# A change to a kernel

A Trainium2 kernel in raw Bass for eight cores. Each change is traced through the code before it is run; then its result is given, and at the end why.

## The inputs

From the reference program:

~~~python
D_MODEL = 1024
BATCH = 1
SEQ = 1024
DEPTH = 1
N_META = 16
BLOCK_Q = 128
HEAD_DIM = 64
N_HEADS_DIFF = 8
DIFF_V_DIM = 2 * HEAD_DIM
D_QK_DIFF = 2 * N_HEADS_DIFF * HEAD_DIM
D_DIFF = N_HEADS_DIFF * DIFF_V_DIM
N_HEADS_SB = 16
D_SB = N_HEADS_SB * HEAD_DIM
D_FF = 4 * D_MODEL
ROPE_THETA = 10000.0
EPS = 1e-6
IN_SIZES = [D_QK_DIFF, D_QK_DIFF, D_DIFF, D_SB, D_SB, D_SB, D_MODEL, D_MODEL]
D_IN = sum(IN_SIZES)
kernel_name = "hybrid_diffattn_stickbreaking_gated"
_drawn_inputs = setup_inputs
def setup_inputs(seed: int = 0) -> dict:
    key = jax.random.key(seed)
    ks = jax.random.split(key, 16)
    nrm = jax.random.normal
    f32 = jnp.float32
    return {
        "x": nrm(ks[0], (BATCH, SEQ, D_MODEL), f32),
        "meta_tokens": nrm(ks[1], (N_META, D_MODEL), f32),
        "norm_mix_g": 1.0 + 0.02 * nrm(ks[2], (DEPTH, D_MODEL), f32),
        "w_in": nrm(ks[3], (DEPTH, D_MODEL, D_IN), f32) * D_MODEL ** -0.5,
        "lambda_q1": 0.1 * nrm(ks[4], (DEPTH, HEAD_DIM), f32),
        "lambda_k1": 0.1 * nrm(ks[5], (DEPTH, HEAD_DIM), f32),
        "lambda_q2": 0.1 * nrm(ks[6], (DEPTH, HEAD_DIM), f32),
        "lambda_k2": 0.1 * nrm(ks[7], (DEPTH, HEAD_DIM), f32),
        "subln_g": 1.0 + 0.02 * nrm(ks[8], (DEPTH, DIFF_V_DIM), f32),
        "w_out_a": nrm(ks[9], (DEPTH, D_DIFF, D_MODEL), f32) * D_DIFF ** -0.5,
        "w_out_b": nrm(ks[10], (DEPTH, D_SB, D_MODEL), f32) * D_SB ** -0.5,
        "w_out": nrm(ks[11], (DEPTH, D_MODEL, D_MODEL), f32) * D_MODEL ** -0.5,
        "norm_mlp_g": 1.0 + 0.02 * nrm(ks[12], (DEPTH, D_MODEL), f32),
        "w_up": nrm(ks[13], (DEPTH, D_MODEL, D_FF), f32) * D_MODEL ** -0.5,
        "w_down": nrm(ks[14], (DEPTH, D_FF, D_MODEL), f32) * D_FF ** -0.5,
        "norm_final_g": 1.0 + 0.02 * nrm(ks[15], (D_MODEL,), f32),
    }
def setup_inputs(seed=0):
    import zlib
    import numpy as np
    out = dict(_drawn_inputs(seed))
    spreads = {}
    factors = {'norm_mix_g': 3.14,
     'lambda_k1': 4.285,
     'lambda_q2': 4.548,
     'subln_g': 18.262,
     'norm_mlp_g': 10.147,
     'norm_final_g': 22.929}
    for name, (base, spread) in spreads.items():
        noise = np.random.default_rng([zlib.crc32(name.encode()), seed]).standard_normal(out[name].shape)
        drawn = base * np.exp(spread * noise) if base else spread * noise
        out[name] = __import__('jax').numpy.asarray(drawn.astype(out[name].dtype))
    for name, factor in factors.items():
        out[name] = (out[name] * factor).astype(out[name].dtype)
    return out
~~~

## The kernel

This version passes the check below. Parts that the changes do not touch are left out, as marked.

~~~python
from contextlib import ExitStack
import itertools
import math
import numpy as np
import concourse.bass as bass
from concourse import mybir
F32 = mybir.dt.float32
F32R = mybir.dt.float32r
ALU = mybir.AluOpType
ACT = mybir.ActivationFunctionType
AXX = mybir.AxisListType.X
CORES = 8
P = 128
BANK = 512
# ... lines 15 to 20 stand in the diff
HD = 64
UNITS = 8
D_FF = 4 * D
EPS = 1e-6
LAM_INIT = 0.8 - 0.6 * math.exp(-0.3 * 0)
SCALE = 1.0 / math.sqrt(HD)
NEG = -1.0e30
ROPE_THETA = 10000.0
K_CHUNKS = [(0, 352), (352, 344), (696, 344)]
KEY_TILES = SEQ // P + 1
TILE_GROUP = 3
GROUPS = KEY_TILES // TILE_GROUP
SLOT = KT * P
UNIT_SLOTS = 6
S_Q, S_KA, S_KB, S_V = 0, 2, 3, 4
GATE_PRODUCTS = 2 * D // BANK
GATE_SLOTS = 4
FIRST_GATE = UNITS * UNIT_SLOTS
N_SLOTS = FIRST_GATE + GATE_PRODUCTS * GATE_SLOTS
RAW, RING = 3, 4
GATE_RAW = RAW + 2
# ... lines 42 to 46 left out
P_Q, P_KA, P_KB, P_V, PRODUCTS = 0, 1, 4, 7, 16
WIDE = 4 * BANK
RAW2, RING2 = 8, 4
HEADS = ("A0", "A1", "B0", "B1")
SCORE_BUF = {"A0": 0, "A1": 1, "B0": 2, "B1": 1}
REST_BUF = {"B0": 3, "B1": 4}
TURN_BUF = {"A": 0, "B0": 2, "B1": 1}
# ... lines 54 to 108 left out
        for kind, what, g in items:
            yield UNITS, (n, 1), kind, UNITS - 1, what, g
ITEMS = list(pe_items())
TURN_NO = {(w, x, g): n for n, (_, _, k, w, x, g) in enumerate([i for i in ITEMS if i[2] == "turn"])}
PROB_NO = {k: n for n, k in enumerate([k for k in TURN_NO if k[1] != "q"])}
# ... lines 114 to 119 left out
def words(ap):
    return ap.bitcast(F32)
class Scratch:
# ... lines 123 to 131 left out
    def sb(self, name, shape, dt=F32):
        return self.ctx.enter_context(self.nc.sbuf_tensor(name, shape, dt))
    def sem(self, name):
        self.used.append(self.nc.alloc_semaphore(name))
        return self.used[-1]
    def sems(self, name, n):
        return [self.sem(f"{name}{i}") for i in range(n)]
def stage_attend(nc, ps, a, hn_hi, hn_lo, outs, o_ssum, o_gain, cos, sin, ident, wide_raw, wide_loaded):
    with Scratch(nc) as s:
# ... lines 141 to 148 left out
        at = s.sb("at", [P, 2, 2, TILE_GROUP * P], F32R)
# ... lines 150 to 162 left out
        mean_eps, rooted = s.sem("mean_eps"), s.sem("rooted")
        scaled, n_turned = s.sem("scaled"), s.sem("n_turned")
        n_hi_done, n_lo_done = s.sem("n_hi_done"), s.sem("n_lo_done")
        ident_zeroed, ident_made, zeroed = s.sem("ident_zeroed"), s.sem("ident_made"), s.sem("zeroed")
        tables, q_tables, lam_loaded = s.sem("tables"), s.sem("q_tables"), s.sem("lam_loaded")
        lam_step, lam_exp = s.sem("lam_step"), s.sem("lam_exp")
        w_loaded = s.sems("w_loaded", GATE_RAW)
        w_hi_done, w_lo_done, w_used = s.sem("w_hi_done"), s.sem("w_lo_done"), s.sem("w_used")
        q_done, ka_done, kb_done, v_done = s.sem("q_done"), s.sem("ka_done"), s.sem("kb_done"), s.sem("v_done")
        q_copied, ka_copied = s.sem("q_copied"), s.sem("ka_copied")
        q_step, q_roped = s.sem("q_step"), s.sem("q_roped")
        swapped = s.sems("swapped", 2)
        sin_done, cos_done, ka_added = s.sem("sin_done"), s.sem("cos_done"), s.sem("ka_added")
# ... lines 176 to 181 stand in the diff
        turned, t_hi_done, t_lo_done = s.sem("turned"), s.sem("t_hi_done"), s.sem("t_lo_done")
        valued, o_parted, o_summed, o_squared = s.sem("valued"), s.sem("o_parted"), s.sem("o_summed"), s.sem("o_squared")
        b_folded, b_shifted, b_summed = s.sem("b_folded"), s.sem("b_shifted"), s.sem("b_summed")
        gate_done, gate_copied = s.sem("gate_done"), s.sem("gate_copied")
        S_BANKS, T_BANK, O_BANK = (4, 5, 6), 3, 7
        N_BANKS = ((6, 7), (4, 5))
        norm_tiles = ["meta"] + list(range(SEQ // P)) + ["q"]
        x_bufs = [mask[:, 0:D], att[:, 0, 0:D], att[:, 1, 0:D], att[:, 2, 0:D], att[:, 3, 0:D], outs[:, 0, :], outs[:, 1, :],
# ... lines 190 to 195 stand in the diff
            t = norm_tiles[n]
            c0, m = norm_place(t)
            return ((hq_hi, hq_lo) if t == "q" else (hn_hi, hn_lo))[low][:, half * 4:half * 4 + 4, c0:c0 + m]
        def product_no(u, p):
            return PRODUCT_NO[u, p]
        def slot_no(u, i):
            return UNIT_SLOTS * u + (i if u else FIRST_SLOTS[i])
        def raw(n):
            at, before = (n % RAW, 0) if n < FIRST_GATE else ((n - FIRST_GATE) % GATE_RAW, FIRST_GATE)
# ... lines 205 to 207 left out
        def slot_used(n):
# ... lines 209 to 214 left out
            return {S_Q: (w_used, 2 * u + 1 if u else 2), S_Q + 1: (q_done, u + 1), S_KA: (ka_done, 3 * u + 3), S_KB: (kb_done, 3 * u + 3),
                    S_V: (w_used, 2 * u + 2 if u else 1), S_V + 1: (v_done, KEY_TILES * (u + 1))}[i]
        def head_a(x):
# ... lines 218 to 223 stand in the diff
            return w_lo[:, slot % RING, k * n:(k + 1) * n]
        with nc.Block() as block:
            @block.sync
            def _(sp):
                def load_x(n):
                    t = norm_tiles[n]
                    src = a["x_rows"] if t == "q" else a["meta_tokens"] if t == "meta" else a["x"][t * P:(t + 1) * P, :]
                    sp.dma_start(x_bufs[n][0:norm_place(t)[1], :], src).then_inc(x_loaded[n], 16)
                def load_w(n):
                    if n >= N_SLOTS:
                        return
                    if n == FIRST_GATE + RAW:
                        sp.wait_ge(ka_lo_done, 3 * UNITS)
# ... lines 237 to 264 left out
                for u in range(UNITS):
                    first = UNIT_SLOTS * u
# ... lines 267 to 280 left out
            def _(pe):
                def turn_tokens(n):
                    m = norm_place(norm_tiles[n])[1]
                    pe.wait_ge(scaled, n + 1)
                    for half in range(2):
                        if n >= 2:
                            pe.wait_ge(n_lo_done, 2 * (n - 2) + half + 1)
                        for x in range(4):
                            kt = half * 4 + x
                            mm = pe.transpose(ps[:, N_BANKS[n % 2][half], x * P:x * P + m],
                                              x_bufs[n][0:m, kt * P:(kt + 1) * P], ident[0:m, 0:m])
                        mm.then_inc(n_turned, 1)
                def wait_bank(u, p):
                    no = product_no(u, p) - 3
# ... lines 295 to 307 left out
                def queries(u, half):
                    out = ps[:, product_no(u, P_Q) % 3, 0:2 * P]
                    slot = slot_no(u, S_Q) + half
                    pe.wait_ge(w_lo_done, slot + 1)
                    for k in range(4 * half, 4 * half + 4):
# ... lines 313 to 315 left out
                        mm = pe.matmul(out, x_hi, hi(slot, k % 4, 2 * P), start=False, stop=(k == KT - 1))
                    mm.then_inc(q_done if half else w_used, 1)
                def gate_slot(n):
# ... lines 319 to 321 left out
                    out, slot = ps[:, product_no(UNITS, g) % 3, :], FIRST_GATE + n
                    pe.wait_ge(w_lo_done, slot + 1)
                    for j in range(2):
# ... lines 325 to 328 left out
                        mm = pe.matmul(out, x_hi, hi(slot, j, BANK), start=False, stop=(k == KT - 1))
                    mm.then_inc(gate_done if i == GATE_SLOTS - 1 else w_used, 1)
                def keys(u, b, c, half):
                    k0, n = K_CHUNKS[c]
                    slot = slot_no(u, (S_KA, S_KB)[b])
                    out = ps[:, product_no(u, (P_KA, P_KB)[b] + c) % 3, 0:n]
                    if c == 0:
                        pe.wait_ge(w_lo_done, slot + 1)
                    for k in range(4 * half, 4 * half + 4):
                        x_hi, x_lo = hn_hi[:, k, k0:k0 + n], hn_lo[:, k, k0:k0 + n]
                        pe.matmul(out, lo(slot, k, P), x_hi, start=(k == 0), stop=False)
                        pe.matmul(out, hi(slot, k, P), x_lo, start=False, stop=False)
                        mm = pe.matmul(out, hi(slot, k, P), x_hi, start=False, stop=(k == KT - 1))
                    if half:
# ... lines 343 to 353 stand in the diff
                        mm = pe.matmul(out, x_hi, hi(slot, k % 4, 2 * P), start=False, stop=(k == KT - 1))
                    if half:
                        mm.then_inc(v_done, 1)
                    elif t == KEY_TILES - 1:
                        mm.then_inc(w_used, 1)
# ... lines 359 to 373 left out
                def scores(u, head):
                    b, h = HEADS.index(head) // 2, HEADS.index(head) % 2
                    no = len(HEADS) * u + HEADS.index(head)
# ... lines 377 to 389 left out
                def turn(u, what, g):
                    no = TURN_NO[u, what, g]
                    if no:
                        pe.wait_ge(t_lo_done, no)
                    if what == "q":
                        pe.wait_ge(q_roped, u + 1)
                        for n in range(len(HEADS)):
                            mm = pe.transpose(ps[:, T_BANK, n * P:(n + 1) * P], q_twice[:, n, :, :].rearrange("p x c -> p (x c)"), ident[:, :])
# ... lines 398 to 403 left out
                    for x in range(TILE_GROUP):
                        k0 = key_col(g * TILE_GROUP + x)
                        mm = pe.transpose(ps[:, T_BANK, x * P:(x + 1) * P], att[:, TURN_BUF[what], k0:k0 + P], ident[:, :])
                    mm.then_inc(turned, 1)
                def weigh(u, what, g):
# ... lines 409 to 417 left out
                    for x in range(TILE_GROUP):
                        t, q = g * TILE_GROUP + x, slice(x * P, (x + 1) * P)
                        if what == "A":
                            out, val = ps[:, O_BANK, 0:2 * P], v[:, t, 0:2, :, :].rearrange("p h x c -> p (h x c)")
                            pe.matmul(out, at[:, ring, 1, q], val, start=(t == 0), stop=False)
                            mm = pe.matmul(out, at[:, ring, 0, q], val, start=False, stop=(t == KEY_TILES - 1))
# ... lines 424 to 440 left out
                for u in range(UNITS + 1):
                    for p, half in itertools.product(range(PRODUCTS if u else P_V), range(2)):
# ... lines 443 to 446 left out
                        while item is not None and item[:2] == (u, (p, half)):
                            _, _, kind, unit, what, g = item
# ... lines 449 to 456 left out
            def _(act):
# ... lines 458 to 499 left out
                def keys_a_high(u, c):
# ... lines 501 to 504 left out
                    act.activation(k_stack[0][0][0:HD, k0:k0 + n], rope[0:HD, j % 2, 0:n], ACT.Copy)
                    act.activation(k_stack[0][1][HD:P, k0:k0 + n], rope[HD:P, j % 2, 0:n], ACT.Copy).then_inc(ka_hi_done, 1)
                def keys_b_high(u, c):
                    j, (k0, n) = 3 * u + c, K_CHUNKS[c]
                    act.wait_ge(kb_done, j + 1)
                    if u:
                        act.wait_ge(scored, 3 * len(HEADS) * u)
# ... lines 512 to 525 stand in the diff
                    if what == "q":
                        if u:
                            act.wait_ge(scored, 3 * len(HEADS) * u)
                        act.activation(qt_hi[:, :], ps[:, T_BANK, :], ACT.Copy).then_inc(t_hi_done, 1)
                        return
                    no = PROB_NO[u, what, g]
                    if no >= 2:
                        act.wait_ge(valued, no - 1)
                    act.activation(at[:, no % 2, 0, :], ps[:, T_BANK, 0:TILE_GROUP * P], ACT.Copy).then_inc(t_hi_done, 1)
# ... lines 535 to 546 left out
                def shift_b(u, h):
                    whole, low = fold_place(h)
                    act.wait_ge(b_folded, 2 * u + h + 1)
                    if u:
                        act.wait_ge(b_summed, 2 * (u - 1) + h + 1)
                    act.activation(low, whole[HD:P, :], ACT.Copy).then_inc(b_shifted, 1)
                def out_part(u):
                    act.wait_ge(b_folded, 2 * u + 2)
                    act.wait_ge(q_roped, min(u + 2, UNITS))
                    if u:
                        act.wait_ge(o_summed, u)
                    act.activation(o_part[:, 0, :].rearrange("p (h c) -> p h c", c=HD), head_a(1), ACT.Copy, scale=z_inv[:, 0:1]).then_inc(o_parted, 1)
# ... lines 559 to 574 left out
                for n in range(len(norm_tiles)):
                    tokens_high(n)
                    for slot in SPLITS_BEHIND.get(n, ()):
                        split(slot)
                    if n + 2 < len(norm_tiles):
                        square(n + 2)
                    if n >= 2:
                        values_high(0, n - 2)
                values_high(0, KEY_TILES - 1)
# ... lines 584 to 589 stand in the diff
                copy_keys(0, 1)
                keys_a_high(0, 0)
                split(slot_no(1, S_Q))
# ... lines 593 to 624 left out
                split(slot_no(2, S_Q))
                turned_high(0, "B0", 2)
# ... lines 627 to 632 stand in the diff
                split(slot_no(2, S_Q + 1))
                values_high(1, 2)
                out_part(0)
                shift_b(0, 1)
# ... lines 637 to 640 left out
                for u in range(2, UNITS):
                    w, first = u - 1, UNIT_SLOTS * u
# ... lines 643 to 656 left out
                    split(first + UNIT_SLOTS)
# ... lines 658 to 662 left out
                    shift_b(w, 0)
                    turned_high(w, "B1", 1)
# ... lines 665 to 674 stand in the diff
                    out_square(w)
                    values_phase(u)
                w, first = UNITS - 1, FIRST_GATE
                turned_high(w, "A", 2)
                split(first + 2)
                split(first + 3)
                for n in range(N_SLOTS - FIRST_GATE):
                    for kind, what, group in GATE_ITEMS.get(n, []):
                        if kind == "turn":
# ... lines 684 to 695 left out
            def _(dve):
                def scale(n):
# ... lines 698 to 717 left out
                def add_sin(u, c):
# ... lines 719 to 721 left out
                    dve.tensor_tensor(rope[:, j % 2, 0:n], rope[:, j % 2, 0:n], rope[:, 2 + j % 2, 0:n], ALU.add).then_inc(ka_added, 1)
                def stack_low(b, src, k0, n):
                    for h in range(2):
                        own, other = slice(h * HD, (h + 1) * HD), slice((1 - h) * HD, (2 - h) * HD)
                        stack = k_stack[b][h]
                        last = dve.tensor_tensor(stack[other, k0:k0 + n], src[own, :], stack[own, k0:k0 + n], ALU.subtract)
                    return last
                def keys_a_low(u, c):
                    j, (k0, n) = 3 * u + c, K_CHUNKS[c]
                    dve.wait_ge(ka_hi_done, j + 1)
                    stack_low(0, rope[:, j % 2, 0:n], k0, n).then_inc(ka_lo_done, 1)
                def keys_b_low(u, c):
# ... lines 734 to 743 stand in the diff
                    if what == "q":
                        dve.tensor_tensor(qt_lo[:, :], ps[:, T_BANK, :], qt_hi[:, :], ALU.subtract).then_inc(t_lo_done, 1)
                        return
                    ring = PROB_NO[u, what, g] % 2
                    dve.tensor_tensor(at[:, ring, 1, :], ps[:, T_BANK, 0:TILE_GROUP * P], at[:, ring, 0, :], ALU.subtract).then_inc(t_lo_done, 1)
                def add_mask(u, head):
                    no, strict = len(HEADS) * u + HEADS.index(head), int(head[0] == "B")
# ... lines 751 to 776 left out
                def scan(u, head):
                    no = 2 * u + (0 if head == "B0" else 1)
# ... lines 779 to 785 left out
                def fold_b(u, h):
                    whole, _ = fold_place(h)
                    dve.wait_ge(valued, VALUE_NO[u, f"B{h}", GROUPS - 1] + 1)
                    if u:
                        dve.wait_ge(b_shifted, 2 * (u - 1) + h + 1)
                        dve.wait_ge(b_summed, 2 * (u - 1) + h + 1)
                    dve.tensor_reduce(whole, ps[:, O_BANK, 2 * P:4 * P].rearrange("p (x c) -> p c x", x=2), AXX, ALU.add).then_inc(b_folded, 1)
# ... lines 793 to 810 left out
                    turned_low(u, "A", 1)
                    values_low(u, 8)
# ... lines 813 to 818 stand in the diff
                    if n:
                        tokens_low(n - 1)
                        for slot in SPLITS_BEHIND.get(n - 1, ()):
                            split(slot)
# ... lines 823 to 825 left out
                for t in (KEY_TILES - 2, KEY_TILES - 1):
# ... lines 827 to 888 left out
                split(slot_no(2, S_Q))
                turned_low(0, "B0", 2)
# ... lines 891 to 896 stand in the diff
                turned_low(0, "B1", 2)
                values_low(1, 1)
                row_max(1, 0)
                split(slot_no(2, S_Q + 1))
                fold_b(0, 1)
# ... lines 902 to 904 left out
                for u in range(2, UNITS):
                    w, first = u - 1, UNIT_SLOTS * u
# ... lines 907 to 916 left out
                    split(first + S_V + 1)
# ... lines 918 to 920 left out
                    add_sin(u, 1)
                    split(first + UNIT_SLOTS)
# ... lines 923 to 932 stand in the diff
                    keys_b_low(u, 2)
# ... lines 934 to 939 stand in the diff
                    fold_b(w, 1)
                    out_sum(w)
                    sum_b(w, 1)
                    values_phase(u)
                w, first = UNITS - 1, FIRST_GATE
                turned_low(w, "A", 2)
                split(first + 2)
                split(first + 3)
                for n in range(N_SLOTS - FIRST_GATE):
                    if n == 7:
                        fold_b(w, 0)
                    for kind, what, group in GATE_ITEMS.get(n, []):
                        if kind == "turn":
# ... lines 953 to 964 left out
            def _(pool):
                def rstd(n):
# ... lines 967 to 1017 left out
def stage_finish(nc, ps, a, outs, o_ssum, o_gain, gates, ident, wide_raw, w_loaded, out, stored):
    FC = D_FF // BANK
    def halves(x, g):
        return [("half", x, g, 0), ("half", x, g, 1)]
# ... lines 1022 to 1034 stand in the diff
    product_no = {t[:2]: n for n, t in enumerate([t for t in using if t[0] != "dn" and t[2] == 0])}
    N = len(using)
    ROWS_OF = {"ub": "ob", "ua": "oa", "wo": "m", "up": "hm"}
    T_BANKS, D_BANKS = (4, 5), (6, 7)
    with Scratch(nc) as s:
        w_hi, w_lo = s.sb("f_hi", [P, RING2, WIDE], F32R), s.sb("f_lo", [P, RING2, WIDE], F32R)
        x_rows, gain, last_gain = s.sb("f_x", [P, D]), s.sb("f_gain", [P, D]), s.sb("f_last_gain", [P, D])
        o_mean, o_root, o_rstd = s.sb("f_o_mean", [P, UNITS]), s.sb("f_o_root", [P, UNITS]), s.sb("f_o_rstd", [P, UNITS])
        merged = s.sb("f_merged", [P, D])
        y = merged
        ssum, rstd = s.sb("f_ssum", [P, 2]), s.sb("f_rstd", [P, 2])
        relu, r = s.sb("f_relu", [P, 2, BANK]), s.sb("f_r", [P, 2, BANK])
        gated = r[:, 0, :]
        wide = {x: [s.sb(f"f_{x}t{i}", [P, n * P], F32R) for i in range(2)] for x, n in (("oa", KT), ("ob", KT), ("r", KT))}
        wide["m"], wide["hm"] = wide["ob"], wide["oa"]
        w_hi_done, w_lo_done, w_used = s.sem("f_w_hi_done"), s.sem("f_w_lo_done"), s.sem("f_w_used")
        x_loaded, gains_loaded = s.sem("f_x_loaded"), s.sem("f_gains_loaded")
        o_meaned, o_rooted, o_inverted = s.sem("f_o_meaned"), s.sem("f_o_rooted"), s.sem("f_o_inverted")
        o_normed = s.sem("f_o_normed")
        ob_hi_done, ob_lo_done = s.sem("f_ob_hi_done"), s.sem("f_ob_lo_done")
        turned, hi_done, lo_done = s.sem("f_turned"), s.sem("f_hi_done"), s.sem("f_lo_done")
        done, emptied = s.sem("f_done"), s.sem("f_emptied")
        merged_done, added, relued = s.sem("f_merged_done"), s.sem("f_added"), s.sem("f_relued")
        squared, meaned, rooted, inverted, normed = (s.sem("f_squared"), s.sem("f_meaned"), s.sem("f_rooted"),
                                                     s.sem("f_inverted"), s.sem("f_normed"))
        source = {"oa": outs[:, 0, :], "m": merged[:, :], "hm": y[:, :]}
        slot_used, count = [], 0
        def splits_behind(at):
            if at + 1 < len(steps) and steps[at + 1][0] == "turn":
                return []
# ... lines 1065 to 1075 stand in the diff
            return w_lo[:, n % RING2, :]
        def split_done(n):
            return w_lo_done, n + 1
        def turned_rows(x, g, i):
            c = g % 2 * BANK
            return wide[x][i][:, c:c + BANK]
        with nc.Block() as block:
            @block.sync
            def _(sp):
                def load_w(n):
                    sp.wait_ge(*split_done(n - RAW2))
                    sp.dma_start(wide_raw(n), a["w_rows"][n]).then_inc(w_loaded[n % RAW2], 16)
                sp.dma_start(x_rows[:, :], a["x_rows"]).then_inc(x_loaded, 16)
                sp.dma_start(gain[:, :], a["norm_mlp_g"].broadcast_to([P, D])).then_inc(gains_loaded, 16)
                sp.dma_start(last_gain[:, :], a["norm_final_g"].broadcast_to([P, D])).then_inc(gains_loaded, 16)
                for n in range(RAW2, N):
# ... lines 1092 to 1098 stand in the diff
            def _(pe):
                def turn(x, g):
                    no = turn_no[x, g]
                    if no >= 2:
                        pe.wait_ge(lo_done, no - 1)
                    if x == "oa":
                        pe.wait_ge(o_normed, 1)
# ... lines 1106 to 1119 stand in the diff
                        bank, rows, tiles = ps[:, D_BANKS[i], :], "r", g
                        first, last = g == 0, g == FC - 1
                    else:
                        bank, rows, tiles = ps[:, product_no[x, g] % 4, :], ROWS_OF[x], i
                        first, last = i == 0, i == 1
                        if first and product_no[x, g] >= 4:
# ... lines 1126 to 1148 stand in the diff
                    if n >= N:
                        return
                    act.wait_ge(w_loaded[n % RAW2], 16 * (n // RAW2 + 1))
                    if n >= RING2:
                        act.wait_ge(*slot_used[n - RING2])
                    act.activation(high_part(n), wide_raw(n), ACT.Copy).then_inc(w_hi_done, 1)
                def high(x, g):
                    no, dst = turn_no[x, g], turned_rows(x, g, 0)
                    act.wait_ge(turned, no + 1)
                    if x == "m":
                        act.wait_ge(done, product_no["ub", 1] + 1)
                    if x == "hm":
                        act.wait_ge(done, product_no["ua", 1] + 1)
                    if x == "r" and g >= 2:
                        act.wait_ge(*slot_used[slot_of["dn", g - 2, 1]])
                    if x == "oa":
                        act.activation(dst, ps[:, T_BANKS[no % 2], :], ACT.Copy, scale=o_gain[:, 0:1]).then_inc(hi_done, 1)
                    else:
                        act.activation(dst, ps[:, T_BANKS[no % 2], :], ACT.Copy).then_inc(hi_done, 1)
                def row_norm(n):
                    act.wait_ge(added, 2 * n + 2)
                    junk = ps[:, 6 - 6 * n:8 - 6 * n, :].rearrange("p b c -> p (b c)")
# ... lines 1171 to 1176 stand in the diff
                    no = product_no["up", f]
# ... lines 1178 to 1184 stand in the diff
                    ob_high(g)
                    split(g)
                act.wait_ge(o_meaned, 1)
                act.activation(o_root[:, :], o_mean[:, :], ACT.Sqrt).then_inc(o_rooted, 1)
# ... lines 1189 to 1203 stand in the diff
                    if n >= N:
                        return
                    dve.wait_ge(w_hi_done, n + 1)
                    dve.tensor_tensor(low_part(n), wide_raw(n), high_part(n), ALU.subtract).then_inc(w_lo_done, 1)
                def low(x, g):
                    no, dst, hi = turn_no[x, g], turned_rows(x, g, 1), turned_rows(x, g, 0)
                    dve.wait_ge(hi_done, no + 1)
                    if x == "oa":
                        dve.scalar_tensor_tensor(out=dst, in0=ps[:, T_BANKS[no % 2], :], scalar=o_gain[:, 0:1], in1=hi,
                                                 op0=ALU.mult, op1=ALU.subtract).then_inc(lo_done, 1)
                    else:
                        dve.tensor_tensor(dst, ps[:, T_BANKS[no % 2], :], hi, ALU.subtract).then_inc(lo_done, 1)
                def empty(x, g):
                    no = product_no[x, g]
                    bank, c = ps[:, no % 4, :], slice(g * BANK, (g + 1) * BANK)
                    dve.wait_ge(done, no + 1)
                    if x == "ub":
                        dve.tensor_tensor(merged[:, c], bank, gates[1][:, c], ALU.mult).then_inc(emptied, 1)
                    elif x == "ua":
                        if g:
                            dve.wait_ge(merged_done, 1)
                        dve.tensor_tensor(gated[:, :], bank, gates[0][:, c], ALU.mult).then_inc(emptied, 1)
                        dve.wait_ge(emptied, no + 1)
                        dve.tensor_tensor(merged[:, c], merged[:, c], gated[:, :], ALU.add).then_inc(merged_done, 1)
                    elif x == "wo":
                        if g == 0:
                            dve.wait_ge(x_loaded, 16)
# ... lines 1231 to 1248 stand in the diff
                dve.tensor_scalar(o_mean[:, :], o_ssum[:, :], 1.0 / P, EPS, ALU.mult, ALU.add).then_inc(o_meaned, 1)
                def ob_low(g):
                    dve.wait_ge(ob_hi_done, g + 1)
                    dve.tensor_tensor(turned_rows("ob", g, 1), outs[:, 1, g * BANK:(g + 1) * BANK], turned_rows("ob", g, 0),
# ... lines 1253 to 1257 left out
                dve.reciprocal(o_rstd[:, :], o_root[:, :]).then_inc(o_inverted, 1)
                dve.wait_ge(o_inverted, 1)
                oa = outs[:, 0, :].rearrange("p (h c) -> p h c", c=P)
                dve.tensor_tensor(oa, oa, o_rstd[:, :].unsqueeze(2).broadcast_to([P, UNITS, P]), ALU.mult).then_inc(o_normed, 1)
# ... lines 1262 to 1283 stand in the diff
    with ExitStack() as keep:
        ps = keep.enter_context(nc.psum_tensor("banks", [P, 8, BANK], F32))
        ident = keep.enter_context(nc.sbuf_tensor("ident", [P, P], F32))
# ... lines 1287 to 1289 left out
        outs = keep.enter_context(nc.sbuf_tensor("outs", [P, 2, D], F32))
        cos, sin = (keep.enter_context(nc.sbuf_tensor(x, [P, L], F32)) for x in ("cos", "sin"))
        with ExitStack() as first:
            hn_hi, hn_lo = (first.enter_context(nc.sbuf_tensor(x, [P, KT, L], F32R)) for x in ("hn_hi", "hn_lo"))
# ... lines 1294 to 1304 left out
def unit_slots(w_in):
    w = w_in.reshape(KT, P, 8, UNITS, P)
    qa, ka, va, qb, kb, vb, ga, gb = range(8)
    slots = []
    for u in range(UNITS):
# ... lines 1310 to 1313 left out
        slots += [both[i].transpose(1, 0, 2).reshape(P, SLOT) for i in range(2)]
    for g in range(GATE_PRODUCTS):
        wide = w_in[:, ga * D + g * BANK:ga * D + (g + 1) * BANK].reshape(GATE_SLOTS, 2, P, BANK)
        slots += [wide[i].transpose(1, 0, 2).reshape(P, SLOT) for i in range(GATE_SLOTS)]
    return np.ascontiguousarray(np.stack(slots))
def row_slots(w_out_a, w_out_b, w_out, w_up, w_down):
    def wide(w, k0, c0):
        return w[k0 * P:(k0 + 4) * P, c0:c0 + BANK].reshape(4, P, BANK).transpose(1, 0, 2).reshape(P, WIDE)
    def product(w, c):
# ... lines 1323 to 1331 stand in the diff
    import concourse.bacc as _bacc
    from concourse.bass_utils import run_bass_kernel_spmd as _run
# ... lines 1334 to 1360 left out
~~~

## The check

Each version is built for the chip and then run in the instruction-level simulator with its race detector on. The run must end, and the outputs must be finite and agree with the reference within bounds. A version can fail by a data race, a semaphore race, a deadlock, NaN or inf, wrong values, a read of memory that it has not written, or a refusal by the build. The simulator fills memory that was never written with NaN and refuses most reads of bytes that still belong to an earlier tile.

## Change 1, to the kernel above

~~~diff
--- before.py
+++ after.py
@@ -15,6 +15,7 @@
 D = 1024
 KT = D // P
 META = 16
+LOW_AT = 32
 SEQ = 1024
 L = META + SEQ
 ROWS = SEQ // CORES
@@ -176,6 +177,7 @@
         ka_hi_done, ka_lo_done = s.sem("ka_hi_done"), s.sem("ka_lo_done")
         kb_hi_done, kb_lo_done = s.sem("kb_hi_done"), s.sem("kb_lo_done")
         v_hi_done, v_lo_done = s.sem("v_hi_done"), s.sem("v_lo_done")
+        meta_stacked, meta_shifted, meta_summed = s.sem("meta_stacked"), s.sem("meta_shifted"), s.sem("meta_summed")
         scored, masked, maxed, shifted = s.sem("scored"), s.sem("masked"), s.sem("maxed"), s.sem("shifted")
         exped, z_inverted, z_coefed, mixed = s.sem("exped"), s.sem("z_inverted"), s.sem("z_coefed"), s.sem("mixed")
         split_b, scanned, taken = s.sem("split_b"), s.sem("scanned"), s.sem("taken")
@@ -190,6 +192,8 @@
                   cos[:, 0:D], sin[:, 0:D], att[:, 4, 0:D]]
         gain = rope[:, :, :].rearrange("p a c -> p (a c)")[:, 0:D]
         junk = s.sb("junk", [P, D])
+        meta_stack = s.sb("meta_stack", [P, KT, LOW_AT + META], F32R)
+        meta_low, meta_sum = junk[0:META, 0:2 * P], junk[0:META, 2 * P:4 * P]
         def norm_place(t):
             return (0, ROWS) if t == "q" else (0, META) if t == "meta" else (META + t * P, P)
         def normed(n, low, half):
@@ -218,6 +222,8 @@
             return ps[:, O_BANK, 0:2 * P].rearrange("p (h x c) -> p h x c", h=2, x=2)[:, :, x, :]
         def fold_place(h):
             return junk[:, (2 * h) * P:(2 * h + 1) * P], junk[0:HD, (2 * h + 1) * P:(2 * h + 2) * P]
+        def value_sums(u, t):
+            return meta_sum if u and t == 0 else ps[0:META if t == 0 else P, product_no(u, P_V + t) % 3, 0:2 * P]
         def hi(slot, k, n):
             return w_hi[:, slot % RING, k * n:(k + 1) * n]
         def lo(slot, k, n):
@@ -343,11 +349,18 @@
                         mm.then_inc((ka_done, kb_done)[b], 1)
                 def values(u, t, half):
                     k0, m = key_col(t), META if t == 0 else P
-                    out = ps[0:m, product_no(u, P_V + t) % 3, 0:2 * P]
+                    out = ps[0:LOW_AT + META if u and t == 0 else m, product_no(u, P_V + t) % 3, 0:2 * P]
                     slot = slot_no(u, S_V) + half
                     if t == 0:
                         pe.wait_ge(w_lo_done, slot + 1)
+                    if u == 1 and t == 0 and half == 0:
+                        pe.wait_ge(meta_stacked, 2)
                     for k in range(4 * half, 4 * half + 4):
+                        if u and t == 0:
+                            x = meta_stack[:, k, :]
+                            pe.matmul(out, x, lo(slot, k % 4, 2 * P), start=(k == 0), stop=False)
+                            mm = pe.matmul(out, x, hi(slot, k % 4, 2 * P), start=False, stop=(k == KT - 1))
+                            continue
                         x_hi, x_lo = hn_hi[:, k, k0:k0 + m], hn_lo[:, k, k0:k0 + m]
                         pe.matmul(out, x_hi, lo(slot, k % 4, 2 * P), start=(k == 0), stop=False)
                         pe.matmul(out, x_lo, hi(slot, k % 4, 2 * P), start=False, stop=False)
@@ -512,14 +525,21 @@
                     bank = ps[:, product_no(u, P_KB + c) % 3, 0:n]
                     act.activation(k_stack[1][0][0:HD, k0:k0 + n], bank[0:HD, :], ACT.Copy)
                     act.activation(k_stack[1][1][HD:P, k0:k0 + n], bank[HD:P, :], ACT.Copy).then_inc(kb_hi_done, 1)
+                def meta_shift(u):
+                    act.wait_ge(v_done, KEY_TILES * u + 1)
+                    if u > 1:
+                        act.wait_ge(meta_summed, u - 1)
+                    act.activation(meta_low, ps[LOW_AT:LOW_AT + META, product_no(u, P_V) % 3, 0:2 * P], ACT.Copy).then_inc(meta_shifted, 1)
                 def values_high(u, t):
                     m = META if t == 0 else P
+                    if u and t == 0:
+                        act.wait_ge(meta_summed, u)
                     act.wait_ge(v_done, KEY_TILES * u + t + 1)
                     if u:
                         act.wait_ge(valued, 3 * GROUPS * u - GROUPS + 1 + t // TILE_GROUP)
                     else:
                         act.wait_ge(zeroed, 3)
-                    act.activation(v[0:m, t, :, 0, :], ps[0:m, product_no(u, P_V + t) % 3, 0:2 * P].rearrange("p (b c) -> p b c", c=HD),
+                    act.activation(v[0:m, t, :, 0, :], value_sums(u, t).rearrange("p (b c) -> p b c", c=HD),
                                    ACT.Copy).then_inc(v_hi_done, 1)
                 def turned_high(u, what, g):
                     act.wait_ge(turned, TURN_NO[u, what, g] + 1)
@@ -584,6 +604,9 @@
                 split(slot_no(0, S_KA))
                 copy_queries(0)
                 split(slot_no(0, S_KB))
+                act.wait_ge(zeroed, 4)
+                act.activation(meta_stack[:, :, 0:META], hn_hi[:, :, 0:META], ACT.Copy).then_inc(meta_stacked, 1)
+                act.activation(meta_stack[:, :, LOW_AT:LOW_AT + META], hn_lo[:, :, 0:META], ACT.Copy).then_inc(meta_stacked, 1)
                 act.wait_ge(lam_step, 4)
                 act.activation(lam_s[:, 2:4], lam_s[:, 0:2], ACT.Exp).then_inc(lam_exp, 1)
                 copy_keys(0, 0)
@@ -627,6 +650,7 @@
                 turned_high(0, "B1", 0)
                 turned_high(0, "B1", 1)
                 shift_b(0, 0)
+                meta_shift(1)
                 values_high(1, 0)
                 values_high(1, 1)
                 turned_high(0, "B1", 2)
@@ -665,10 +689,11 @@
                     keys_b_high(u, 2)
                     turned_high(w, "B1", 2)
                     split(first + UNIT_SLOTS + 1)
+                    meta_shift(u)
+                    out_part(w)
+                    shift_b(w, 1)
                     values_high(u, 0)
                     values_high(u, 1)
-                    out_part(w)
-                    shift_b(w, 1)
                     exp(u, 0)
                     values_high(u, 2)
                     values_high(u, 3)
@@ -734,10 +759,16 @@
                     j, (k0, n) = 3 * u + c, K_CHUNKS[c]
                     dve.wait_ge(kb_hi_done, j + 1)
                     stack_low(1, ps[:, product_no(u, P_KB + c) % 3, 0:n], k0, n).then_inc(kb_lo_done, 1)
+                def meta_add(u):
+                    dve.wait_ge(meta_shifted, u)
+                    if u > 1:
+                        dve.wait_ge(v_hi_done, KEY_TILES * (u - 1) + 1)
+                        dve.wait_ge(v_lo_done, KEY_TILES * (u - 1) + 1)
+                    dve.tensor_tensor(meta_sum, ps[0:META, product_no(u, P_V) % 3, 0:2 * P], meta_low, ALU.add).then_inc(meta_summed, 1)
                 def values_low(u, t):
                     m = META if t == 0 else P
                     dve.wait_ge(v_hi_done, KEY_TILES * u + t + 1)
-                    dve.tensor_tensor(v[0:m, t, :, 1, :], ps[0:m, product_no(u, P_V + t) % 3, 0:2 * P].rearrange("p (b c) -> p b c", c=HD),
+                    dve.tensor_tensor(v[0:m, t, :, 1, :], value_sums(u, t).rearrange("p (b c) -> p b c", c=HD),
                                       v[0:m, t, :, 0, :], ALU.subtract).then_inc(v_lo_done, 1)
                 def turned_low(u, what, g):
                     dve.wait_ge(t_hi_done, TURN_NO[u, what, g] + 1)
@@ -813,6 +844,7 @@
                 dve.memset(ones[:, :], 1.0).then_inc(zeroed, 1)
                 dve.memset(words(v[:, 0, :, :, :].rearrange("p h x c -> p (h x c)")), 0.0).then_inc(zeroed, 1)
                 dve.memset(minus_half[:, :], -0.5).then_inc(zeroed, 1)
+                dve.memset(words(meta_stack[:, :, :].rearrange("p k c -> p (k c)")), 0.0).then_inc(zeroed, 1)
                 dve.wait_ge(g_loaded, 16)
                 for n in range(len(norm_tiles)):
                     scale(n)
@@ -891,6 +923,7 @@
                 turned_low(0, "B1", 0)
                 fold_b(0, 0)
                 turned_low(0, "B1", 1)
+                meta_add(1)
                 values_low(1, 0)
                 sum_b(0, 0)
                 add_mask(1, "A0")
@@ -923,10 +956,10 @@
                     times_cos(u, 2)
                     keys_a_low(u, 1)
                     turned_low(w, "B1", 0)
+                    fold_b(w, 0)
                     add_sin(u, 2)
                     keys_b_low(u, 0)
                     keys_a_low(u, 2)
-                    fold_b(w, 0)
                     keys_b_low(u, 1)
                     sum_b(w, 0)
                     turned_low(w, "B1", 1)
@@ -934,6 +967,7 @@
                     turned_low(w, "B1", 2)
                     split(first + UNIT_SLOTS + 1)
                     add_mask(u, "A0")
+                    meta_add(u)
                     row_max(u, 0)
                     values_low(u, 0)
                     values_low(u, 1)
@@ -1022,13 +1056,15 @@
     def turn_of(x, g):
         return [("turn", x, g, 0)]
     steps = halves("ub", 0) + turn_of("oa", 0) + turn_of("oa", 1) + halves("ub", 1) + halves("ua", 0)
-    steps += [("half", "ua", 1, 0)] + turn_of("m", 0) + [("half", "ua", 1, 1), ("half", "wo", 0, 0), ("half", "wo", 1, 0)] + turn_of("m", 1)
-    steps += [("half", "wo", 0, 1), ("half", "wo", 1, 1)] + turn_of("hm", 0) + turn_of("hm", 1) + halves("up", 0)
-    steps += [("half", "up", 1, 0)] + turn_of("r", 0) + [("half", "up", 1, 1)]
+    steps += [("half", "ua", 1, 0)] + turn_of("m", 0) + [("half", "ua", 1, 1), ("half", "wo", 0, 0)] + turn_of("m", 1)
+    steps += [("half", "wo", 1, 0), ("half", "wo", 0, 1), ("front", "wo", 1, 1)] + turn_of("hm", 0) + [("half", "wo", 1, 1)]
+    steps += [("front", "up", 0, 0)] + turn_of("hm", 1) + [("half", "up", 0, 0), ("half", "up", 1, 0), ("half", "up", 0, 1), ("half", "up", 1, 1)]
+    steps += [("half", "up", 2, 0)] + turn_of("r", 0) + [("half", "up", 2, 1)]
     for f in range(1, FC):
-        steps += halves("up", f) if f > 1 else []
+        steps += halves("up", f + 1) if 1 < f < FC - 1 else []
         steps += [("half", "dn", f - 1, 0)] + turn_of("r", f) + [("half", "dn", f - 1, 1)]
     steps += halves("dn", FC - 1)
+    fronts = {t[1:] for t in steps if t[0] == "front"}
     turn_no = {t[1:3]: n for n, t in enumerate([t for t in steps if t[0] == "turn"])}
     using = [t[1:] for t in steps if t[0] == "half"]
     slot_of = {t: n for n, t in enumerate(using)}
@@ -1065,11 +1101,15 @@
             first = at
             while steps[first][0] == "turn":
                 first -= 1
+            if steps[first][0] == "front":
+                return []
             return [slot_of[steps[first][1:]] + RING2]
         for x, g, i in using:
             last = x != "dn" and i == 1
             count += not last
             slot_used.append((done, product_no[x, g] + 1) if last else (w_used, count))
+        wo = slot_of["wo", 0, 0] + RING2
+        LOW_SPLITS = {("wo", 1, 0): (), ("wo", 0, 1): (wo + 1,), ("wo", 1, 1): (wo + 2,), ("up", 0, 0): (wo + 3, wo + 4)}
         def high_part(n):
             return w_hi[:, n % RING2, :]
         def low_part(n):
@@ -1092,7 +1132,7 @@
                     load_w(n)
                 for half in range(2):
                     c = slice(half * BANK, (half + 1) * BANK)
-                    sp.wait_ge(normed, half + 2)
+                    sp.wait_ge(normed, half + 3)
                     sp.dma_start(out[:, c], y[:, c]).then_inc(stored, 16)
                 sp.wait_ge(stored, 32)
             @block.tensor
@@ -1106,14 +1146,14 @@
                     elif x == "m":
                         pe.wait_ge(merged_done, g + 1)
                     elif x == "hm":
-                        pe.wait_ge(normed, 1)
+                        pe.wait_ge(normed, g + 1)
                     elif x == "r":
                         pe.wait_ge(emptied, product_no["up", g] + 1)
                     src = r[:, g % 2, :] if x == "r" else source[x][:, g * BANK:(g + 1) * BANK]
                     for i in range(4):
                         mm = pe.transpose(ps[:, T_BANKS[no % 2], i * P:(i + 1) * P], src[:, i * P:(i + 1) * P], ident[:, :])
                     mm.then_inc(turned, 1)
-                def half(x, g, i):
+                def half(x, g, i, tiles4):
                     slot = slot_of[x, g, i]
                     ring = slot % RING2
                     if x == "dn":
@@ -1126,23 +1166,26 @@
                             pe.wait_ge(emptied, product_no[x, g] - 3)
                     if x == "ub" and g == 0:
                         pe.wait_ge(ob_lo_done, tiles + 1)
-                    elif g == 0 or x == "dn":
+                    elif g == 0 or x == "dn" or rows == "hm":
                         pe.wait_ge(lo_done, turn_no[rows, tiles] + 1)
                     if slot == slot_of["dn", 0, 0]:
                         pe.wait_ge(squared, 1)
                     pe.wait_ge(*split_done(slot))
                     x_hi, x_lo = turned_rows(rows, tiles, 0), turned_rows(rows, tiles, 1)
-                    for k in range(4):
+                    for k in tiles4:
                         kc, wc = slice(k * P, (k + 1) * P), slice(k * BANK, (k + 1) * BANK)
                         pe.matmul(bank, x_hi[:, kc], w_lo[:, ring, wc], start=(first and k == 0), stop=False)
                         pe.matmul(bank, x_lo[:, kc], w_hi[:, ring, wc], start=False, stop=False)
                         mm = pe.matmul(bank, x_hi[:, kc], w_hi[:, ring, wc], start=False, stop=(last and k == 3))
-                    mm.then_inc(slot_used[slot][0], 1)
+                    if tiles4[-1] == 3:
+                        mm.then_inc(slot_used[slot][0], 1)
                 for kind, x, g, i in steps:
                     if kind == "turn":
                         turn(x, g)
+                    elif kind == "front":
+                        half(x, g, i, (0, 1))
                     else:
-                        half(x, g, i)
+                        half(x, g, i, (2, 3) if (x, g, i) in fronts else (0, 1, 2, 3))
             @block.scalar
             def _(act):
                 def split(n):
@@ -1171,6 +1214,7 @@
                     if n:
                         act.wait_ge(emptied, len(product_no))
                     act.activation(junk, x_rows[:, :], ACT.Square, accum_out=ssum[:, n:n + 1]).then_inc(squared, 1)
+                def row_root(n):
                     act.wait_ge(meaned, n + 1)
                     act.activation(rstd[:, n:n + 1], ssum[:, n:n + 1], ACT.Sqrt).then_inc(rooted, 1)
                 def rectify(f):
@@ -1178,7 +1222,9 @@
                     act.wait_ge(done, no + 1)
                     if f >= 2:
                         act.wait_ge(emptied, no - 1)
-                    act.activation(relu[:, f % 2, :], ps[:, no % 4, :], ACT.Relu).then_inc(relued, 1)
+                    if f == 0:
+                        act.wait_ge(inverted, 1)
+                    act.activation(relu[:, f % 2, :], ps[:, no % 4, :], ACT.Relu, scale=rstd[:, 0:1]).then_inc(relued, 1)
                 def ob_high(g):
                     act.activation(turned_rows("ob", g, 0), outs[:, 1, g * BANK:(g + 1) * BANK], ACT.Copy).then_inc(ob_hi_done, 1)
                 for g in range(2):
@@ -1189,15 +1235,18 @@
                 for n in range(2, RING2):
                     split(n)
                 for at, (kind, x, g, i) in enumerate(steps):
+                    if kind == "front":
+                        continue
                     if kind == "turn":
-                        if x == "hm" and g == 0:
+                        high(x, g)
+                        if x == "hm" and g == 1:
                             row_norm(0)
-                        high(x, g)
                     elif x == "up" and i == 1:
                         rectify(g)
                     for n in splits_behind(at):
                         split(n)
                 row_norm(1)
+                row_root(1)
             @block.vector
             def _(dve):
                 def split(n):
@@ -1231,18 +1280,20 @@
                         dve.tensor_tensor(x_rows[:, c], bank, x_rows[:, c], ALU.add).then_inc(emptied, 1)
                         dve.wait_ge(emptied, no + 1)
                         dve.sem_inc(added, 1)
+                        if g == 0:
+                            dve.wait_ge(gains_loaded, 32)
+                        dve.tensor_tensor(y[:, c], x_rows[:, c], gain[:, c], ALU.mult).then_inc(normed, 1)
                     else:
                         dve.wait_ge(relued, g + 1)
                         if g >= 2:
                             dve.wait_ge(turned, turn_no["r", g - 2] + 1)
                         dve.scalar_tensor_tensor(out=r[:, g % 2, :], in0=bank, scalar=0.0, in1=relu[:, g % 2, :],
                                                  op0=ALU.max, op1=ALU.mult).then_inc(emptied, 1)
-                def row_rstd(n):
+                def row_mean(n):
                     dve.wait_ge(squared, n + 1)
                     dve.tensor_scalar(ssum[:, n:n + 1], ssum[:, n:n + 1], 1.0 / D, EPS, ALU.mult, ALU.add).then_inc(meaned, 1)
-                    dve.wait_ge(rooted, n + 1)
-                    dve.reciprocal(rstd[:, n:n + 1], rstd[:, n:n + 1]).then_inc(inverted, 1)
-                    dve.wait_ge(inverted, n + 1)
+                def row_inverse(n, of):
+                    dve.reciprocal(rstd[:, n:n + 1], of[:, n:n + 1]).then_inc(inverted, 1)
                 def row_scale(n, row_gain, c):
                     dve.scalar_tensor_tensor(out=y[:, c], in0=x_rows[:, c], scalar=rstd[:, n:n + 1], in1=row_gain[:, c],
                                              op0=ALU.mult, op1=ALU.mult).then_inc(normed, 1)
@@ -1262,22 +1313,27 @@
                 for n in range(2, RING2):
                     split(n)
                 for at, (kind, x, g, i) in enumerate(steps):
+                    if kind == "front":
+                        continue
                     if kind == "turn":
-                        if x == "hm" and g == 0:
-                            dve.wait_ge(gains_loaded, 32)
-                            row_rstd(0)
-                            row_scale(0, gain, slice(0, D))
                         low(x, g)
+                        if x == "hm" and g == 1:
+                            row_mean(0)
+                            dve.wait_ge(meaned, 1)
+                            row_inverse(0, ssum)
                     elif x != "dn" and i == 1:
                         empty(x, g)
-                    for n in splits_behind(at):
+                    for n in LOW_SPLITS[steps[at][1:]] if kind == "half" and steps[at][1:] in LOW_SPLITS else splits_behind(at):
                         split(n)
                 for half in range(2):
                     c = slice(half * BANK, (half + 1) * BANK)
                     dve.wait_ge(*slot_used[N - 2 + half])
-                    dve.wait_ge(normed, 1)
+                    dve.wait_ge(normed, 2)
                     dve.tensor_tensor(x_rows[:, c], ps[:, D_BANKS[half], :], x_rows[:, c], ALU.add).then_inc(added, 1)
-                row_rstd(1)
+                row_mean(1)
+                dve.wait_ge(rooted, 1)
+                row_inverse(1, rstd)
+                dve.wait_ge(inverted, 2)
                 for half in range(2):
                     row_scale(1, last_gain, slice(half * BANK, (half + 1) * BANK))
 def build(nc, a, out):
@@ -1323,9 +1379,9 @@
         return [wide(w, k0, c * BANK) for k0 in (0, 4)]
     slots = [x for w in (w_out_b, w_out_a) for c in range(2) for x in product(w, c)]
     slots += [wide(w_out, k0, c * BANK) for k0 in (0, 4) for c in range(2)]
-    slots += product(w_up, 0)
+    slots += [wide(w_up, k0, c * BANK) for k0 in (0, 4) for c in range(2)] + product(w_up, 2)
     for f in range(D_FF // BANK):
-        slots += product(w_up, f + 1) if f + 1 < D_FF // BANK else []
+        slots += product(w_up, f + 2) if 0 < f < D_FF // BANK - 2 else []
         slots += [wide(w_down, 4 * f, c * BANK) for c in range(2)]
     return np.ascontiguousarray(np.stack(slots))
 def kernel(**inputs):
~~~

### Trace

1. The diff, hunk by hunk.
- `LOW_AT = 32`; semaphores `meta_stacked`, `meta_shifted`, `meta_summed`.
- New SBUF `meta_stack` [128, 8, 48]; `meta_low` and `meta_sum` are views of `junk[0:16]`, columns 0:256 and 256:512. `value_sums` picks `meta_sum` for tile 0 of units 1 to 7.
- PE `values`: tile 0 of a later unit becomes two matmuls per k over `meta_stack`, output rows 0:48.
- ACT: `meta_shift`, a wait in `values_high`, two copies into `meta_stack`, a call for unit 1, and in the unit loop `meta_shift(u)` with `out_part(w)` and `shift_b(w, 1)` now in front of `values_high(u, 0)`.
- DVE: `meta_add`, a memset, calls for unit 1 and in the loop; `fold_b(w, 0)` moves earlier.
- `stage_finish`: new step order with "front" halves, `LOW_SPLITS`, `normed` counts, root and inverse split, the scale moved into `rectify`, and `row_slots` reordered.

2. `meta_stack` contents. The DVE memset zeroes all 48 columns per k and makes the fourth `zeroed` increment; ACT waits `zeroed` 4, then writes columns 0:16 and 32:48, two increments. PE waits `meta_stacked` 2 before unit 1's tile-0 value products. Are the meta columns of `hn_lo` complete when ACT copies them? ACT has already issued `values_high(0, KEY_TILES - 1)`, which waits `v_done` 9, and PE's tile-0 products of unit 0 consumed those columns. The 16 middle columns stay zero. This closes. The growth is 8·48·4 = 1536 bytes per partition; the total cannot be formed, because most allocations are left out.

3. Arithmetic of the stacked product. Output rows 0:16 get hn_hi·(w_lo + w_hi), rows 32:48 get hn_lo·(w_lo + w_hi). The old form omitted hn_lo·w_lo, so the sum is no worse. `meta_shift` reads PSUM partitions 32:48 and writes SBUF partitions 0:16. `meta_add` has one PSUM and one SBUF input, both starting at partition 0, within the PSUM limit the Trainium skill gives for VectorE. Legal.

4. Does `meta_low` overwrite live data for unit 1? `fold_place(0)` is `junk[:, 0:128]` and `junk[0:64, 128:256]`, which covers `meta_low` exactly.
- ACT: `shift_b(0, 0)`, then `meta_shift(1)`, `values_high(1, 0)`.
- DVE: `fold_b(0, 0)`, `turned_low(0, "B1", 1)`, `meta_add(1)`, `values_low(1, 0)`, then `sum_b(0, 0)`.
`meta_add(1)` waits `meta_shifted` 1, so `sum_b(0, 0)` comes after the overwrite. The body of `sum_b` is left out. However, `shift_b` and `fold_b` both wait `b_summed` before rewriting their fold buffers, which indicates that `sum_b` is their last reader. Sixteen rows of head B0 in unit 0 would then be lost. The accesses are ordered through semaphores, so this would be wrong values rather than a race.

5. The same question for u = 2 (w = 1). DVE runs `sum_b(1, 0)` before `turned_low(1, "B1", 1)`. PE's next turn waits `t_lo_done`, and ACT's `turned_high(1, "B1", 2)` waits `turned` before `meta_shift(2)`. The overwrite therefore follows the sum. This closes for the loop.

6. Does the moved `out_part(w)` on ACT still have its producer in time? Its first line is `act.wait_ge(b_folded, 2 * u + 2)`, called with w. Only `fold_b` increments `b_folded` in the printed code: (0,0) gives 1, (0,1) gives 2, (1,0) gives 3, (1,1) gives 4. For u = 2, `out_part(1)` waits for 4, which is `fold_b(1, 1)`.

ACT order in the loop after the change: `turned_high(w, "B1", 2)`, a split, `meta_shift(u)`, `out_part(w)`, `shift_b(w, 1)`, `values_high(u, 0)`.

DVE order in the loop: `turned_low(w, "B1", 2)`, a split, `add_mask(u, "A0")`, `meta_add(u)`, `row_max(u, 0)`, `values_low(u, 0)`, `values_low(u, 1)`, then `fold_b(w, 1)`. The hunk covers old lines 934 to 939, and the line printed next is `fold_b(w, 1)`, so nothing stands between.

7. The cycle in numbers, u = 2. `values_low(2, 0)` begins with `dve.wait_ge(v_hi_done, KEY_TILES * u + t + 1)`, which is 19. Units 0 and 1 give at most 18. The 19th increment belongs to `values_high(2, 0)` on ACT. ACT cannot reach it until `out_part(1)` sees `b_folded` 4. The 4th increment comes from `fold_b(1, 1)`, which DVE reaches only after `values_low(2, 0)`. Each engine waits for an instruction behind the other's blocked wait.

Could anything else raise either count? `values_high` for u = 2 cannot run early, since one ACT stream issues it in program order, and `b_folded` has no other printed increment. PE cannot release it either: neither blocked wait is on a PE semaphore. Before the change `values_high(u, 0)` and `values_high(u, 1)` stood ahead of `out_part(w)`, so DVE passed both `values_low` calls and reached the fold. The cycle is closed and independent of timing.

8. Does unit 1 stop sooner? ACT runs `values_high(1, 0)`, `values_high(1, 1)`, `turned_high(0, "B1", 2)`, a split and `values_high(1, 2)` before `out_part(0)`. DVE needs at most that split before `fold_b(0, 1)`. `meta_shift(1)` waits `v_done` 10, tile 0 of unit 1, and `shift_b(0, 0)` ahead of it waits `b_folded` 1, which DVE has already issued. No cycle there.

9. `meta_sum` against `fold_place(1)`: `meta_add(2)` follows `sum_b(0, 1)` on DVE, and `fold_b(1, 1)` follows `values_low(2, 0)`, which has waited for ACT's read of `meta_sum`. No race is met before the stop. This very protection puts the fold after the values and so supplies one arm of the cycle.

10. `stage_finish`, briefly. The new slot order is wo (0,0), (1,0), (0,1), (1,1), the same interleaving for up 0 and 1, then up 2, dn 0, up 3, dn 1 and so on; `row_slots` emits exactly that. `row_inverse(0, ssum)` gives 1/(mean + EPS), and r is that scale times relu squared, so the squared norm factor is right. `normed` reaches 2 from wo and 4 at the end, matching the waits 3 and 4 before the stores. Nothing there fails before step 7.

11. Weighing. Step 4 points to wrong values in unit 0, but those would show only in a finished output. Step 7 stops ACT and DVE at the first trip of the unit loop, u = 2, on every schedule. The forecast is a deadlock: ACT in `out_part(1)` on `b_folded` 4, DVE in `values_low(2, 0)` on `v_hi_done` 19.

Verdict before the run: it deadlocks (chance of passing: 2 in 100).

### Result

The version failed with a data race.

~~~text
RaceCondition: Single-core race (core 0)
WRITE(junk) without proper synchronization with prior op WRITE(junk) which is Activation instruction #106, but this WRITE is only synchronized with Activation instructions through #104.
Prior Instruction I-5133 : ACT Activation wait:S[b_folded]>=1 out=[dt.float32@junk_set+128:[[1024, 64], [1, 128]]] in=[dt.float32@junk_set+65536:[[1024, 64], [1, 128]], 0, 1, 0] func=ActivationFunctionType.Copy  update:S[b_shifted]++1
Current Instruction I-5135 : ACT Activation wait:S[v_done]>=10 out=[dt.float32@junk_set:[[1024, 16], [1, 256]]] in=[dt.float32@banks_set+132096:[[4096, 16], [1, 256]], 0, 1, 0] func=ActivationFunctionType.Copy  update:S[meta_shifted]++1
~~~

## Trying a fix

ACT #106 is `shift_b(0, 0)`, writing `junk[0:64, 128:256]` and raising `b_shifted`. The current write is the added `meta_shift(1)`: `v_done` 10 precedes a copy into `junk[0:16, 0:256]`. At that write ACT is synchronized only through #104. The alias `meta_low` overlaps the fold buffer, which `sum_b(0, 0)`, now behind `meta_add(1)`, likely still has to read. A wait for `b_shifted` alone would leave that loss, so `meta_shift` needs `b_summed` 2u - 1 and the sum must come first. Behind it, `out_part(1)` wants `b_folded` 4 while DVE waits for `v_hi_done` 19 before that fold: the moved ACT calls must follow `values_high`. The same aliasing in `meta_sum` leaves `fold_b(w, 1)` behind an unawaited read by `values_low(u, 0)`; it gets a `v_lo_done` wait.

~~~diff
--- before.py
+++ after.py
@@ -530,4 +530,5 @@
                     if u > 1:
                         act.wait_ge(meta_summed, u - 1)
+                    act.wait_ge(b_summed, 2 * u - 1)
                     act.activation(meta_low, ps[LOW_AT:LOW_AT + META, product_no(u, P_V) % 3, 0:2 * P], ACT.Copy).then_inc(meta_shifted, 1)
                 def values_high(u, t):
@@ -691,8 +692,8 @@
                     split(first + UNIT_SLOTS + 1)
                     meta_shift(u)
+                    values_high(u, 0)
+                    values_high(u, 1)
                     out_part(w)
                     shift_b(w, 1)
-                    values_high(u, 0)
-                    values_high(u, 1)
                     exp(u, 0)
                     values_high(u, 2)
@@ -818,4 +819,6 @@
                     whole, _ = fold_place(h)
                     dve.wait_ge(valued, VALUE_NO[u, f"B{h}", GROUPS - 1] + 1)
+                    if h and u + 1 < UNITS:
+                        dve.wait_ge(v_lo_done, KEY_TILES * (u + 1) + 1)
                     if u:
                         dve.wait_ge(b_shifted, 2 * (u - 1) + h + 1)
@@ -924,7 +927,7 @@
                 fold_b(0, 0)
                 turned_low(0, "B1", 1)
+                sum_b(0, 0)
                 meta_add(1)
                 values_low(1, 0)
-                sum_b(0, 0)
                 add_mask(1, "A0")
                 turned_low(0, "B1", 2)
~~~

`sum_b(w, 0)` now precedes the wait in `meta_shift(u)` for every unit, and its `b_summed` increment likely carries the order of `shift_b(w, 0)`. ACT reaches `values_high(2, 0)` before `out_part(1)`, so the 19th `v_hi_done` arrives. The new `v_lo_done` wait counts an instruction already issued on DVE. No buffer is added. Risks are left-out bodies of `sum_b` and `out_square`, the earlier `fold_b(w, 0)` against PE's order, and the new finish stage. A pass is somewhat more likely than not. Chance of passing: 62 in 100.

The patched version passed the check.

The run confirms the patched version as a whole in the simulator; it was not run on a chip. The patch cures the fault: `meta_shift` now waits for `b_summed`, so the sum reads its buffer before it is overwritten. It gives up the ACT order of the change and starts `meta_shift` only after the sum. "must follow `values_high`" is too strong: the DVE fold and sum could move ahead of `meta_add(u)` instead, if PE's left-out order allows, `meta_add(u)` waits for the sum, and the new `v_lo_done` wait in `fold_b` is dropped, since it counts `values_low(u, 0)`, which would then come later. The `v_lo_done` wait and the restored order were not tested alone. What `sum_b` waits for and reads is a guess at left-out lines, marked likely only in part.

## Why change 1 failed

The message points to the rule: an earlier write by ACT itself counts as finished for ACT only through a wait, direct or by way of another engine, or an explicit drain. Program order on ACT is not enough.

Before the change the fold buffers had this protection. `shift_b` waits for `b_summed` of the unit before, and `fold_b` for `b_shifted` and `b_summed`, before either writes them again. The new views brought a writer that asked for neither.

A chip would likely be harmed anyway (not run): in the failing version DVE reached `sum_b(0, 0)` only after `meta_add(1)`, so its input would already hold meta products, if `sum_b`, whose body is left out, is the last reader, as the `b_summed` waits indicate.

The trace in hindsight. Step 4 went wrong. It found the overlapping buffers and the adjacent calls `shift_b(0, 0)` and `meta_shift(1)`, then asserted that "The accesses are ordered through semaphores". That was checked only for `sum_b(0, 0)` against the overwrite, through the wait of `meta_add(1)`, not for ACT's two writes: program order was taken for completion. Step 9's "No race is met before the stop" is false for the same reason. Step 11 repeats the error: the overlap of step 4 did not need "a finished output" to show, since the race detector stopped the run at the second write.

The deadlock of steps 6 and 7 holds on the printed lines but was never seen in a run: the race comes in unit 1, before u = 2, and the patched version no longer has the cycle. There `values_high(u, 0)` and `values_high(u, 1)` stand ahead of `out_part(w)` again, so DVE can pass both `values_low` calls and reach `fold_b(w, 1)`. The wrong values suspected in step 4 are met by the move of `sum_b(0, 0)` ahead of `meta_add(1)`, together with the new `b_summed` wait.

To carry over. When a new temporary reuses columns of a scratch buffer, list the waits between each write and every earlier read or write that it overlaps, including two adjacent writes on the same engine, because this checker does not accept ACT program order as completion.
